# A change to a kernel

A Trainium2 kernel in raw Bass. Each change is traced through the code before it is run; then its result is given, and at the end why.

## The inputs

From the reference program:

~~~python
D_MODEL = 1024
BATCH = 1
SEQ = 256
DEPTH = 2
DEC_BATCH = 8
DEC_SEQ = 4
PAST_LEN = 2048
PAGE_SIZE = 128
MIX_WIDTH = D_MODEL
CONV_WIDTH = MIX_WIDTH // 2
CONV_K = 3
DN_HEADS = 4
DN_HEAD_DIM = (MIX_WIDTH - CONV_WIDTH) // DN_HEADS
DN_WIDTH = DN_HEADS * DN_HEAD_DIM
DN_CONV_K = 4
DN_CHUNK = 64
D_FF = 2816
N_EXPERTS = 8
TOP_K = 2
D_EXPERT = D_FF // 2
N_DENSE = (DEPTH + 1) // 2
N_MOE = DEPTH // 2
DEEPNORM_ALPHA = (2.0 * DEPTH) ** 0.25
DEEPNORM_BETA = (8.0 * DEPTH) ** -0.25
LN_EPS = 1e-5
RMS_EPS = 1e-6
OFF_CB = 0
OFF_CC = OFF_CB + CONV_WIDTH
OFF_CH = OFF_CC + CONV_WIDTH
OFF_QKV = OFF_CH + CONV_WIDTH
OFF_Z = OFF_QKV + 3 * DN_WIDTH
OFF_BETA = OFF_Z + DN_WIDTH
OFF_A = OFF_BETA + DN_HEADS
P_TOTAL = OFF_A + DN_HEADS
kernel_name = 'hymba_conv_gdn_deepnorm_adaln_step'
F32 = jnp.float32
_drawn_inputs = setup_inputs
def setup_inputs(seed: int = 0) -> dict:
    key = jax.random.key(seed)
    ks = jax.random.split(key, 32)
    nrm = jax.random.normal
    d = D_MODEL
    dt = jnp.exp(jax.random.uniform(ks[10], (DEPTH, DN_HEADS), F32, np.log(1e-3), np.log(1e-1)))
    return {
        'x_prompt': nrm(ks[0], (BATCH, SEQ, d), F32),
        'x_sample': nrm(ks[1], (DEC_BATCH, DEC_SEQ, d), F32),
        'state_conv': nrm(ks[2], (DEPTH, DEC_BATCH, CONV_K - 1, CONV_WIDTH), F32),
        'state_dn_conv': nrm(ks[3], (DEPTH, DEC_BATCH, DN_CONV_K - 1, 3 * DN_WIDTH), F32),
        'state_dn': 0.1 * nrm(ks[4], (DEPTH, DEC_BATCH, DN_HEADS, DN_HEAD_DIM, DN_HEAD_DIM), F32),
        'c_prompt': nrm(ks[5], (BATCH, d), F32),
        'c_sample': nrm(ks[6], (DEC_BATCH, d), F32),
        'w_in': nrm(ks[7], (DEPTH, d, P_TOTAL), F32) * d ** -0.5,
        'conv_w': nrm(ks[8], (DEPTH, CONV_K, CONV_WIDTH), F32) * CONV_K ** -0.5,
        'dn_conv_w': nrm(ks[9], (DEPTH, DN_CONV_K, 3 * DN_WIDTH), F32) * DN_CONV_K ** -0.5,
        'a_log': jnp.log(jax.random.uniform(ks[11], (DEPTH, DN_HEADS), F32, 1.0, 16.0)),
        'dt_bias': dt + jnp.log(-jnp.expm1(-dt)),
        'dn_norm_w': 1.0 + 0.02 * nrm(ks[12], (DEPTH, DN_HEAD_DIM), F32),
        'w_out': nrm(ks[13], (DEPTH, MIX_WIDTH, d), F32) * MIX_WIDTH ** -0.5 * DEEPNORM_BETA,
        'w_ada': nrm(ks[14], (DEPTH, d, 6 * d), F32) * d ** -0.5 * 0.2,
        'b_ada': 0.02 * nrm(ks[15], (DEPTH, 6 * d), F32),
        'ln_g': 1.0 + 0.02 * nrm(ks[16], (DEPTH, 2, d), F32),
        'ln_b': 0.02 * nrm(ks[17], (DEPTH, 2, d), F32),
        'w_ff_gate': nrm(ks[18], (N_DENSE, d, D_FF), F32) * d ** -0.5,
        'w_ff_up': nrm(ks[19], (N_DENSE, d, D_FF), F32) * d ** -0.5,
        'w_ff_down': nrm(ks[20], (N_DENSE, D_FF, d), F32) * D_FF ** -0.5 * DEEPNORM_BETA,
        'w_router': nrm(ks[21], (N_MOE, d, N_EXPERTS), F32) * d ** -0.5,
        'b_router': 0.01 * nrm(ks[22], (N_MOE, N_EXPERTS), F32),
        'w_exp_gate': nrm(ks[23], (N_MOE, N_EXPERTS, d, D_EXPERT), F32) * d ** -0.5,
        'w_exp_up': nrm(ks[24], (N_MOE, N_EXPERTS, d, D_EXPERT), F32) * d ** -0.5,
        'w_exp_down': nrm(ks[25], (N_MOE, N_EXPERTS, D_EXPERT, d), F32) * D_EXPERT ** -0.5 * DEEPNORM_BETA,
    }
def setup_inputs(seed=0):
    import zlib
    import numpy as np
    out = dict(_drawn_inputs(seed))
    spreads = {}
    factors = {'dn_norm_w': 7.359, 'b_router': 4.078}
    for name, (base, spread) in spreads.items():
        noise = np.random.default_rng([zlib.crc32(name.encode()), seed]).standard_normal(out[name].shape)
        drawn = base * np.exp(spread * noise) if base else spread * noise
        out[name] = jnp.asarray(drawn.astype(out[name].dtype))
    for name, factor in factors.items():
        out[name] = (out[name] * factor).astype(out[name].dtype)
    return out
~~~

## The kernel

This version passes the check below. Parts that the changes do not touch are left out, as marked.

~~~python
from contextlib import ExitStack
import concourse.bass as bass
from concourse import mybir
F32 = mybir.dt.float32
F32R = mybir.dt.float32r
ALU = mybir.AluOpType
ACT = mybir.ActivationFunctionType
AX_X = mybir.AxisListType.X
P = 128
D = 1024
KT = D // P
NP_ = 256
# ... lines 13 to 16 left out
DEPTH = 2
# ... lines 18 to 28 left out
FT = FF // P
# ... lines 30 to 32 left out
QTR = KT // 2
# ... lines 34 to 39 left out
BLK = 2048
RAW = 6
# ... lines 42 to 44 left out
ADA_CB = 6 * D // 512
# ... lines 46 to 50 left out
XUP = 2 * XCB
# ... lines 52 to 61 left out
SLOTS = []
# ... lines 63 to 127 left out
def paired(l, c):
    return (l, c // 4) == (0, 0)
def ada_ends(l, c):
    return c % 2 == 1 if paired(l, c) else c % 4 == 3
def steps_of():
    s = [('start',), ('params',)]
    ada = [(l, c) for l in range(DEPTH) for c in range(ADA_CB)]
    last = []
    def more_ada(n=1):
        for _ in range(n):
            if ada:
                a = ada.pop(0)
                if last:
                    s.append(('adaT', *last.pop()))
                s.append(('ada', *a))
                if ada_ends(*a):
                    last.append(a)
    def flush():
        if last:
            s.append(('adaT', *last.pop()))
    def tile(l, m, t):
        s.append(('pt', l, m, t))
    for l in range(DEPTH):
# ... lines 151 to 236 left out
        more_ada()
# ... lines 238 to 242 left out
        more_ada()
        solve('X', 32)
# ... lines 245 to 256 stand in the diff
        if l == 0:
            filler(2)
# ... lines 259 to 266 stand in the diff
        s += [('wh', l, 0), ('wl', l, 0)]
        if l == 0:
            more_ada()
            filler()
        filler()
        one('c2')
# ... lines 273 to 279 left out
        one('wc')
# ... lines 281 to 299 stand in the diff
            s += [('moe', l)]
    assert not ada and not last
    return s
STEPS = steps_of()
# ... lines 304 to 307 left out
def banks_of(step):
# ... lines 309 to 314 left out
    if k == 'ada':
# ... lines 316 to 354 left out
    if k == 'c2':
# ... lines 356 to 358 left out
    if k == 'lnm':
        return one(6, 7)
    return {}
def positions():
    n = m = a = 0
    out = []
    for s in STEPS:
        out.append((n, m, a))
        if s[0] == 'ada':
            n, a = n + 2, a + 2
        elif s[0] in ('pt', 'wo') and s[3] == 0:
            n, m = n + 1, m + (s[0] == 'wo')
        elif s[0] == 'ffn':
            n, m = n + FFN_BLOCKS, m + FFN_BLOCKS
    return out
DOWN_BANKS = ((0, 1), (7, 5))
UP_CB = FF // 256
UP_ROUNDS = UP_CB // 3
DOWN_K = [8, 8, 6]
FFN_BLOCKS = 2 * UP_CB + 12
POS = positions()
W_SLOT = {_s[:3]: _p[0] % RAW for _s, _p in zip(STEPS, POS) if _s[0] in ('pt', 'wo') and _s[3] == 0}
W_TURN = {_s[:3]: _p[0] // RAW for _s, _p in zip(STEPS, POS) if _s[0] in ('pt', 'wo') and _s[3] == 0}
W_SPLIT = {_s[:3]: _p[1] for _s, _p in zip(STEPS, POS) if _s[0] == 'wo' and _s[3] == 0}
SPLITS = []
for _s, (_n, _m, _a) in zip(STEPS, POS):
    if _s[0] == 'wo' and _s[3] == 0:
        SPLITS.append((_n, BLK))
# ... lines 387 to 402 stand in the diff
def half_of(m):
    return (m + 1) % SPLIT
THREE = [s[1:] for s in STEPS if s[0] == 'ts']
TILE_FULL = {}
ADDED = {}
C0_FULL = []
_f = [0] * 8
for _s in STEPS:
# ... lines 411 to 416 left out
    if _s[0] == 'wo':
        ADDED[_s[1:]] = _f[_s[3]]
# ... lines 419 to 448 left out
def rep(ap, at, n):
    a = ap.unsqueeze(at)
    shape = list(a.shape)
    shape[at] = n
    return a.broadcast_to(shape)
def program(nc, ins, outs, steps=None):
    steps = STEPS if steps is None else steps
    with ExitStack() as ctx:
# ... lines 457 to 459 left out
        def S(name):
            if name not in sems:
                sems[name] = ctx.enter_context(nc.semaphore(name))
            return sems[name]
        bank = [ctx.enter_context(nc.psum_tensor(f"bank{i}", [P, 512], F32)) for i in range(8)]
        full = [S(f"bank_full{i}") for i in range(8)]
        read = [S(f"bank_read{i}") for i in range(8)]
        raw = sb("raw", [P, RAW, BLK])
# ... lines 468 to 472 left out
        xT = sb("xT", [P, KT, N])
# ... lines 474 to 497 left out
        cT = sb("cT", [P, KT, 32])
# ... lines 499 to 507 left out
        base = nc.sbuf_base
        base = (base + 63) // 64 * 64
        limit = nc.sbuf_usable_end
        def at(name, off, shape, dt=F32):
# ... lines 512 to 523 left out
        TT_O = o; o += U
# ... lines 525 to 530 left out
        QD_O = o; o += 4 * P
# ... lines 532 to 594 left out
        XSQ = nc.alloc_sbuf_tensor_at("XSQ", [P, KT, N], F32, offset=ul_at)
        XSUM = at("XSUM", 2 * FT * N, [P, 2, N])
        MSQ = at("MSQ", TT_O + KT * N + 2 * N + 2 * NS + 2 * KT * (2 + NSEQ), [P, N])
        LNM = at("LNM", TT_O + KT * N, [P, N])
        LNR = at("LNR", TT_O + KT * N + N, [P, N])
# ... lines 600 to 606 left out
        WR = at("WR", QD_O, [P, KT, 32])
# ... lines 608 to 670 left out
        GSL = at_m("GSL", o, [P, len(SLOTS)]); o += len(SLOTS)
# ... lines 672 to 706 left out
        def _(sp):
# ... lines 708 to 720 left out
            def step(s, i, base):
# ... lines 722 to 747 left out
                elif k == 'ada':
                    l, c = s[1], s[2]
                    for half in range(2):
                        slot = (n + half) % RAW
# ... lines 752 to 828 left out
        def _(pool):
            count = [0]
            def then(ins_):
                count[0] += 1
                ins_.then_inc(S("pool_step"), 1)
                pool.wait_ge(S("pool_step"), count[0])
# ... lines 835 to 884 left out
            keep(v, [[NT, NSEQ]], NT - 1, -1)
# ... lines 886 to 913 stand in the diff
                    s4 = slice(4 * q, 4 * q + 4)
                    for h in range(H):
                        dec = EG[:, 4, h * NS:h * NS + NS].rearrange("p (s t) -> p s t", t=NT)[:, s4, NT - 1]
                        op = pool.tensor_tensor(SD[:, s4, h, :], SD[:, s4, h, :], rep(dec, 2, P), ALU.mult)
# ... lines 918 to 935 stand in the diff
                if base[b] + nth - 1 > 0:
# ... lines 937 to 966 left out
            def rest_block(g):
# ... lines 968 to 975 left out
                if b < SUP:
                    ci, up, half = b // 4, b // 2 % 2, b % 2
                    x_, to = UG[:, 4 * half:4 * half + 4, SLOTS[i][1]:SLOTS[i][1] + n_], 2 * up + 1
                    first, last = half == 0, half == 1
# ... lines 980 to 986 left out
                else:
                    h, q = DOWN[b - SUP]
                    x_, to = HRX[:, 4 * q:4 * q + kk, P:P + n_], (5 if h else 7)
                    first, last = q == 0, q == 2
# ... lines 991 to 1005 left out
            def sum_part(x, src, first=False, last=False):
                return pe.matmul(bank[6 + x][:, 0:N], ones[:, :], src, start=first, stop=last)
# ... lines 1008 to 1016 left out
            def spin(b, c, n):
                for _ in range(n):
                    pe.matmul(bank[b][:, c:c + P], ones[:, :], ident[:, :], start=True, stop=True)
            def ba_pair(l, q):
                pe.wait_ge(S("u_made"), QTR * 2 * l + q + 1)
# ... lines 1022 to 1026 left out
                return mm
            def sum_rows(src):
                for h in range(H):
                    mm = pe.matmul(bank[2][32 * h:32 * h + 32, 0:N], ones[:, 0:32], src[:, h, :], start=True, stop=True)
                return mm
            def step(s, i, base):
                n, m, a = POS[i]
                k = s[0]
                l = s[1] if len(s) > 1 else 0
                if k == 'start':
# ... lines 1037 to 1055 left out
                        mm = pe.transpose(bank[2][:, d * 9:d * 9 + 9], CSI[:, d * P:d * P + P], ident[0:9, 0:9])
                    mm.then_inc(full[2], 1)
                elif k == 'ada':
                    if a == 0:
                        pe.wait_ge(read[2], base[2])
                    c = s[2]
                    two = paired(l, c)
                    if c % (2 if two else 4) == 0:
                        fill(base, 4)
                    for half in range(2):
                        slot = (n + half) % RAW
                        pe.wait_ge(S(f"raw_full{slot}"), 16 * ((n + half) // RAW + 1))
                        if not two:
                            d = 2 * (c % 4) + half
                            for g in range(4):
                                mm = pe.matmul(bank[4][32 * g:32 * g + 32, :], cT[:, d, :], raw[:, slot, g * 512:g * 512 + 512],
                                               start=(d == 0), stop=(d == KT - 1))
                            mm.then_inc(S("ada_used"), 1)
                        elif half == 1:
                            for d in (0, 2):
                                for x in range(2):
                                    for y in range(2):
                                        at, w_ = 32 * (2 * x + y), raw[:, (n + x) % RAW, (d + y) * 512:(d + y) * 512 + 512]
                                        mm = pe.matmul(bank[4][at:at + 32, :], cT[:, c % 2 * 4 + d + y, :], w_,
                                                       start=(c % 2 == 0 and d == 0), stop=(c % 2 == 1 and d == 2))
                                    if d == 2:
                                        mm.then_inc(S("ada_used"), 1)
                        if half == 0 and (l, s[2]) == (0, 2):
                            turn_past(0, base)
                        elif half == 0 and (l, s[2]) == (0, 3):
                            pe.wait_ge(S("consts_made"), 1)
                            fill(base, 7)
                            ba_pair(0, 0)
                            ba_pair(0, 1)
                elif k == 'adaT':
# ... lines 1091 to 1094 left out
                    for j in range(4):
                        if paired(l, s[2]):
# ... lines 1097 to 1100 left out
                elif k == 'ba':
                    fill(base, 0)
                    slot = W_SLOT['pt', l, 0]
# ... lines 1104 to 1106 left out
                    for q in range(QTR):
# ... lines 1108 to 1111 left out
                        if q == 0:
                            pe.wait_ge(S(f"raw_full{slot}"), 16 * (W_TURN['pt', l, 0] + 1))
# ... lines 1114 to 1139 left out
                elif k in ('pt', 'pa'):
                    t = s[3]
                    slot = W_SLOT['pt', *s[1:3]]
# ... lines 1143 to 1361 left out
                elif k == 'on':
                    pe.wait_ge(S("o_squared"), l + 1)
# ... lines 1364 to 1371 left out
                elif k == 'lnm':
                    which = 2 * l + s[2]
                    fill(base, 6)
# ... lines 1375 to 1389 stand in the diff
                    sum_part(1, XSQ[:, 7, :], last=True).then_inc(full[7], 1)
                elif k == 'ffn':
                    for b in (0, 1, 2, 3, *DOWN_BANKS[1]):
                        fill(base, b)
                    def up_block(r, b, first):
# ... lines 1395 to 1398 left out
                        if not (first and c == 0):
                            pe.wait_ge(S("ffn_gate_read") if pair == 0 else S("ffn_up_read"), r * 3 + c)
                        if r == 0 and b == 0 and first:
                            s_ = half_of(m)
# ... lines 1403 to 1409 stand in the diff
                                        mm = mm3(bank[t][:, 0:N], wh[:, k, t * P:t * P + P], wl[:, k, t * P:t * P + P],
# ... lines 1411 to 1424 left out
                    for r in range(0, 2):
                        for c in range(2):
                            for q in range(3):
                                b = 3 * c + q
                                name, v = lo_of(m2 + b)
                                pe.wait_ge(S(name), r * 6 + v)
                                pe.wait_ge(S("h_split"), 4 * q + DOWN_K[q] // 2)
                                if q == 0:
                                    pe.wait_ge(S(f"down_read{c}"), r + 1)
                                for t in range(2):
                                    mm = tiles(None, DOWN_BANKS[c][t], t, m2 + b, DOWN_K[q], HH[:, 8 * q:8 * q + DOWN_K[q], :],
                                               HL[:, 8 * q:8 * q + DOWN_K[q], :], start=(q == 0), stop=(q == 2))
                                    if (r, c, q, t) == (1, 1, 2, 0):
                                        mm.then_inc(S("down6_made"), 1)
                                mm.then_inc(S("ffn_mm"), 1)
                elif k == 'moe':
# ... lines 1441 to 1455 left out
                    for q in range(QTR):
                        spin(5, 0, 11 if q == 0 else 3)
                        pe.wait_ge(S("u_made"), QTR * (2 * l + 1) + q + 1)
# ... lines 1459 to 1538 left out
                    for g in range(XFIRST[DENSE]):
# ... lines 1540 to 1558 left out
                        else:
                            cb = (b - XUP) // 2
# ... lines 1561 to 1649 left out
                    for g in range(XFIRST[DENSE], NX):
# ... lines 1651 to 1661 left out
                        if b < SUP:
                            ci, up, half = b // 4, b // 2 % 2, b % 2
# ... lines 1664 to 1707 left out
        def _(act):
# ... lines 1709 to 1714 left out
            def hi_part(m):
                n, cols = SPLITS[m]
                act.wait_ge(S(f"raw_full{n % RAW}"), 16 * (n // RAW + 1))
                act.activation(hi[half_of(m)][:, 0:cols], raw[:, n % RAW, 0:cols], ACT.Copy).then_inc(S("hi_made"), 1)
# ... lines 1719 to 1727 left out
            def scale_x(ab):
                for d in range(KT):
                    op = act.activation(xT[:, d, :], xT[:, d, :], ACT.Identity, bias=ab[:, 1, d:d + 1],
                                        scale=ab[:, 0, d:d + 1])
                op.then_inc(S("x_scaled"), 1)
            def squares(d, n_):
                act.activation(XSQ[:, d:d + n_, :], xT[:, d:d + n_, :], ACT.Square).then_inc(S("x_squared"), 1)
            def exps():
                act.preload_act_table_set("natural_log_exp_and_others")
            def rsqrt(dst, src_banks, base, scale, eps_col, name):
                b, = src_banks
                got(base, b)
                act.activation(dst, bank[b][:, 0:N], ACT.Ln, bias=eps[:, eps_col:eps_col + 1], scale=scale).then_inc(read[b], 1)
                act.wait_ge(read[b], base[b] + 1)
                act.activation(dst, dst, ACT.Exp, scale=-0.5).then_inc(S(name), 1)
            def step(s, i, base):
# ... lines 1744 to 1746 left out
                if k == 'start':
                    act.wait_ge(S("c_loaded"), 32)
                    act.activation(CSI[:, :], CIN[:, :], ACT.Silu).then_inc(S("c_silu"), 1)
                    for d in range(1, KT, 2):
                        got(base, d)
                        act.copy(xT[:, d, :], bank[d][:, 0:N]).then_inc(read[d], 1)
# ... lines 1753 to 1756 left out
                elif k == 'ada':
                    if ada_ends(l, s[2]):
                        act.wait_ge(S("ada_used"), a + 2)
                        if base[5] > 0:
                            act.wait_ge(full[5], base[5])
                        act.copy(adas[:, :], bank[4][:, :]).then_inc(read[4], 1)
# ... lines 1763 to 1771 stand in the diff
                                op = act.activation(U_[:, d, 0:NP_], xT[:, d, 0:NP_], ACT.Identity,
                                                    bias=UAB[:, 1, d, 0:1], scale=UAB[:, 0, d, 0:1])
                            op.then_inc(S("u_wide"), 1)
                        if which == 0:
                            if q == 0:
                                for d in ds:
                                    act.activation(UH[:, d, 0:NP_], xT[:, d, 0:NP_], ACT.Identity,
                                                   bias=UAB[:, 1, d, 0:1], scale=UAB[:, 0, d, 0:1])
                                act.wait_ge(S("u_made"), QTR * (which + 1) + q + 1)
                                act.activation(UH[:, 0:2, NP_:N], U_[:, 0:2, NP_:N], ACT.Copy).then_inc(S("uh_made"), 1)
                            else:
                                act.wait_ge(S("u_made"), QTR * (which + 1) + q + 1)
# ... lines 1784 to 1791 stand in the diff
                        act.wait_ge(S("u_made"), QTR * (2 * l + 1) + q + 1)
# ... lines 1793 to 1796 left out
                elif k == 'xs':
                    act.wait_ge(S("u_made"), QTR * (2 * l + 1))
                    if l == 0:
                        act.activation(xT[:, :, :], xT[:, :, :], ACT.Copy, scale=ALPHA).then_inc(S("x_scaled"), 1)
                    else:
                        scale_x(XAM)
                elif k == 'ba':
                    got(base, 7)
                    act.copy(pb[:, 0:N - NS], bank[7][:, 0:NP_])
                    act.copy(pb[:, NP_:NP_ + P].rearrange("p (h t) -> p h t", h=H), rep(bank[7][:, NP_:N], 1, H)).then_inc(read[7], 1)
# ... lines 1807 to 1823 left out
                elif k == 'ts':
                    j = THREE.index(s[1:])
                    n_ = next(p[0] for x, p in zip(STEPS, POS) if x == ('pt', *s[1:3], 0))
                    act.wait_ge(S(f"raw_full{n_ % RAW}"), 16 * (n_ // RAW + 1))
# ... lines 1828 to 1920 left out
                elif k == 'tokk' or k == 'tokv':
# ... lines 1922 to 1924 left out
                    for q, b in enumerate((2, 3, 6) if k == 'tokk' else (7, 2, 3)):
                        got(base, b)
                        for x, u in enumerate([4 * q + y for y in range(4)] if q < 2 else [8]):
                            mm = act.activation(dst[:, u, :], bank[b][:, x * P:x * P + P], ACT.Copy,
                                                scale=small[:, sc + u:sc + u + 1])
# ... lines 1930 to 1936 left out
                elif k == 'wt':
                    got(base, 2)
                    act.activation(WT[:, :, :], bank[2][:, :], ACT.Copy, scale=-1.0).then_inc(read[2], 1)
# ... lines 1940 to 1945 left out
                elif k == 'c2':
# ... lines 1947 to 1950 left out
                    act.activation(SQO[:, :, :], OT[:, :, :], ACT.Square).then_inc(S("o_squared"), 1)
# ... lines 1952 to 1965 left out
                elif k == 'lnm':
# ... lines 1967 to 1970 left out
                        act.wait_ge(S("x_added"), 2)
# ... lines 1972 to 1982 stand in the diff
                elif k == 'ffn':
                    def after(r, b):
                        act.wait_ge(S("ffn_mm"), r * 6 + (b + 1))
                        hb = m + b + 2
                        act.wait_ge(S(f"raw_full{(n + b + 2) % RAW}"), r * 16 + 16 * ((n + b + 2) // RAW + 1))
                        act.activation(hi[half_of(hb)][:, :], raw[:, (n + b + 2) % RAW, :], ACT.Copy).then_inc(S("hi_made"), 1)
# ... lines 1989 to 2005 left out
                    for b in range(2 * UP_CB, FFN_BLOCKS):
# ... lines 2007 to 2012 left out
                        if x in (3, 6, 9):
                            q = x // 3 - 1
                            act.wait_ge(S(f"down_read{q % 2}"), q // 2 + 2)
                            squares(2 * q, 2)
                elif k == 'moe':
# ... lines 2018 to 2067 left out
                    for g in range(XFIRST[DENSE], NX):
# ... lines 2069 to 2103 left out
                        if r == NE - 2 and b in (2, 4, 6, 8):
# ... lines 2105 to 2108 left out
                            else:
                                n_ = CAPS[NE - 1]
                                act.activation(G7[0:n_, (j - 2) * 512:(j - 1) * 512], bank[3][0:n_, :], ACT.Copy,
                                               scale=GSL[0:n_, len(SLOTS) - 1:len(SLOTS)]).then_inc(read[3], 1)
# ... lines 2113 to 2132 left out
                    for c in range(3):
                        n_ = Y_ROWS[c]
                        act.wait_ge(S("y_made"), c + 1)
                        act.activation(RS[0:n_, c:c + 1], MV[0:n_, c, 1:2], ACT.Ln, bias=eps[0:n_, 0:1]).then_inc(S("ln_rstd"), 1)
                        act.wait_ge(S("ln_rstd"), 2 * DEPTH - 1 + 2 * c + 1)
                        act.activation(RS[0:n_, c:c + 1], RS[0:n_, c:c + 1], ACT.Exp, scale=-0.5).then_inc(S("ln_rstd"), 1)
# ... lines 2139 to 2146 left out
        def _(dve):
            count = [0]
            count_u = [0]
            def then(ins_):
                count[0] += 1
                ins_.then_inc(S("dve_step"), 1)
                dve.wait_ge(S("dve_step"), count[0])
# ... lines 2154 to 2158 left out
            def add_scaled(src, d, l, g, tmp):
# ... lines 2160 to 2162 left out
                then(dve.tensor_tensor(tmp.rearrange("p (s t) -> p s t", s=NSEQ),
                                       src[:, NP_:N].rearrange("p (s t) -> p s t", s=NSEQ),
                                       rep(gate[:, 1:], 2, NT), ALU.mult))
                return dve.tensor_tensor(xT[:, d, NP_:N], tmp, xT[:, d, NP_:N], ALU.add)
            def centre(q):
                v = xT[:, 2 * q:2 * q + 2, :]
                dve.tensor_tensor(v, v, rep(LNM[:, :], 1, 2), ALU.subtract).then_inc(S("norm_dve"), 1)
            def make_u(U, fac, add, q, wide=True):
                d = slice(2 * q, 2 * q + 2)
                v = U[:, d, NP_:N].rearrange("p k (s t) -> p k s t", s=NSEQ)
                xs = xT[:, d, NP_:N].rearrange("p k (s t) -> p k s t", s=NSEQ)
                dve.tensor_tensor(v, xs, rep(fac[:, d, 1:], 3, NT), ALU.mult).then_inc(S("u_scaled"), 1)
                count_u[0] += 1
                for d_ in (2 * q, 2 * q + 1) if wide else ():
                    dve.tensor_scalar(U[:, d_, 0:NP_], xT[:, d_, 0:NP_], fac[:, d_, 0:1], add[:, d_, 0:1],
# ... lines 2178 to 2183 stand in the diff
                dve.tensor_tensor(UL[:, v, :], U32[:, v, :], UH[:, v, :].bitcast(F32), ALU.subtract).then_inc(S("u_split"), 1)
            def w_low(l, d, x):
                dve.wait_ge(S("w_hi"), KT * l + W_HI.index(d) + 1)
                dve.tensor_tensor(WIL[:, d, :], x, WIH[:, d, :].bitcast(F32), ALU.subtract).then_inc(S("w_split"), 1)
            def low(n, m, r, b):
# ... lines 2189 to 2191 left out
                dve.tensor_tensor(lo[s_][:, 0:cols], raw[:, (n + b) % RAW, 0:cols],
                                  hi[s_][:, 0:cols].bitcast(F32), ALU.subtract).then_inc(S("lo_made"), 1)
# ... lines 2194 to 2198 left out
            def step(s, i, base):
# ... lines 2200 to 2203 left out
                if k == 'start':
                    for d in range(0, KT, 2):
                        got(base, d)
                        dve.tensor_copy(xT[:, d, :], bank[d][:, 0:N]).then_inc(read[d], 1)
                elif k == 'params':
# ... lines 2209 to 2221 left out
                    dve.tensor_copy(cT[:, :, 0:9], bank[2][:, 0:72].rearrange("p (k j) -> p k j", j=9)).then_inc(read[2], 1)
# ... lines 2223 to 2264 left out
                elif k == 'gb':
                    dve.wait_ge(S("gate_exps"), 2 * l + 1)
                    then(dve.tensor_scalar(w(96), w(96), 1.0, None, ALU.add))
                    then(dve.reciprocal(w(208), w(96)))
                    dve.wait_ge(S("gate_exps"), 2 * l + 2)
                    then(dve.scalar_tensor_tensor(w(80), w(48), 0.0, w(128), ALU.max, ALU.add))
                    then(dve.tensor_tensor(w(64), w(80), par[:, 1, l, :], ALU.mult))
                    dve.tensor_tensor(GU[:, 0:8, :], rep(tri[:, :], 1, 8), rep(small[:, 64:72], 2, P), ALU.mult)
                    dve.tensor_scalar(GU[:, 8, :], tri4[:, :], small[:, 72:73], None, ALU.mult).then_inc(S("g_made"), 1)
                elif k in ('pt', 'wo'):
                    t = s[3]
                    b = t
                    if k == 'wo':
# ... lines 2278 to 2283 stand in the diff
                        last = add_scaled(bank[b], 2 * s[2] + t, l, 2, WTM[:, t, :])
# ... lines 2285 to 2288 left out
                    else:
                        what, blk_ = W_IN[s[2]]
                        if what == 'h':
                            j = (blk_ - 4) * 2 + t
                            got(base, b)
                            for x, (dst, sl) in enumerate(zip(halves(CH[:, j, :], CK - 1), (slice(0, NP_), slice(NP_, N)))):
# ... lines 2295 to 2400 left out
                elif k == 'ts':
                    j = THREE.index(s[1:])
                    slot = W_SLOT['pt', *s[1:3]]
# ... lines 2404 to 2528 left out
                elif k == 'sa':
# ... lines 2530 to 2532 left out
                    for h, b in enumerate((2, 3, 6, 7)):
                        dve.wait_ge(full[b], base[b])
                        v = SD[:, s4, h, :]
                        dve.tensor_tensor(v, v, bank[b][:, :].rearrange("p (s t) -> p s t", t=P), ALU.add).then_inc(read[b], 1)
# ... lines 2537 to 2550 left out
                elif k == 'lnm':
# ... lines 2552 to 2558 left out
                    dve.tensor_tensor(UAB[:, 0, :, :], sc_, rep(g_, 2, 1 + NSEQ), ALU.mult)
                    then(dve.tensor_tensor(UAB[:, 1, :, :], sc_, rep(b_, 2, 1 + NSEQ), ALU.mult))
                    dve.tensor_tensor(UAB[:, 1, :, :], UAB[:, 1, :, :], mod[:, l2, sh:sh + KT, :], ALU.add).then_inc(S("norm_dve"), 1)
                    xab = XAB if s2 else XAM
                    dve.tensor_scalar(xab[:, 0, :], g_, ALPHA, None, ALU.mult)
# ... lines 2564 to 2583 stand in the diff
                        if l == 1:
                            dve.wait_ge(S("sd_stored"), 32)
                            dve.wait_ge(S("sp_stored"), 32)
                    def scale(q):
# ... lines 2588 to 2604 stand in the diff
                    dve.wait_ge(S("sd_stored"), 16)
                    dve.wait_ge(S("sp_stored"), 16)
                    def finish(r, c):
# ... lines 2608 to 2620 left out
                        dve.tensor_tensor(HL[:, bass.ds(j * 2, 2), :], HF[:, :, :], HH[:, bass.ds(j * 2, 2), :].bitcast(F32),
                                          ALU.subtract).then_inc(S("h_split"), 1)
                    for c in range(2):
                        dve.nop().then_inc(S(f"down_read{c}"), 1)
# ... lines 2625 to 2630 left out
                        finish(0, c)
                    for cb in range(4):
# ... lines 2633 to 2638 stand in the diff
                            dve.wait_ge(S("ffn_mm"), 2 * UP_CB + 3 * cb + 3)
                        for t in range(2):
                            if (cb, t) == (3, 1):
                                dve.wait_ge(S("ffn_mm"), 2 * UP_CB + 3 * cb + 3)
                            last = add_scaled(bank[DOWN_BANKS[cb % 2][t]], 2 * cb + t, l, 5, WTM2[:, t, :])
                            if (cb, t) == (3, 0):
                                last.then_inc(S("x_added"), 1)
                        last.then_inc(S(f"down_read{cb % 2}"), 1)
                    dve.wait_ge(S("down_read1"), 3)
                    dve.nop().then_inc(S("x_added"), 1)
                elif k == 'moe':
# ... lines 2650 to 2662 left out
                    dve.tensor_tensor(PR[:, :, :], lg, rep(top, 2, NE), ALU.subtract).then_inc(S("logits_shifted"), 1)
# ... lines 2664 to 2668 left out
                    def ut_lo(x):
                        dve.wait_ge(S("uth_made"), x + 1)
                        v = slice(x // NTT * 512, x // NTT * 512 + 512)
                        dve.tensor_tensor(UTL[:, x % NTT, v], bank[x][0:TT, :], UTH[:, x % NTT, v].bitcast(F32),
                                          ALU.subtract).then_inc(S("utl_made"), 1)
# ... lines 2674 to 2728 left out
                    for g in range(XFIRST[DENSE]):
# ... lines 2730 to 2747 left out
                        elif b >= XUP and b % 2 == 1:
                            cb = (b - XUP) // 2
# ... lines 2750 to 2871 left out
~~~

## The check

Each version is built for the chip and then run in the instruction-level simulator with its race detector on. The run must end, and the outputs must be finite and agree with the reference within bounds. A version can fail by a data race, a semaphore race, a deadlock, NaN or inf, wrong values, a read of memory that it has not written, or a refusal by the build. The simulator fills memory that was never written with NaN and refuses most reads of bytes that still belong to an earlier tile.

## Change 1, to the kernel above

~~~diff
--- before.py
+++ after.py
@@ -245,12 +245,9 @@
         one('v8')
         filler()
         solve('Y', 32)
-        if l == 0:
-            more_ada()
+        more_ada()
         solve('X', 64)
         filler()
-        if l == 0:
-            more_ada()
         solve('Y', 64)
         filler()
         one('tokv')
@@ -259,8 +256,6 @@
         filler()
         one('wt')
         filler()
-        if l == 0:
-            more_ada()
         one('c0')
         filler()
         one('c1')
@@ -281,19 +276,22 @@
         s += [('wh', l, 1), ('su', l, 0), ('sm', l, 0), ('wl', l, 1)]
         s += [('wo', l, 0, 0), ('wo', l, 0, 1), ('wh', l, 2), ('wl', l, 2)]
         s += [('wo', l, 1, 0), ('sa', l, 0), ('wo', l, 1, 1), ('wh', l, 3), ('wl', l, 3)]
-        if l == 0:
-            more_ada()
+        more_ada()
         s += [('su', l, 1), ('sm', l, 1), ('wo', l, 2, 0), ('sa', l, 1), ('wo', l, 2, 1)]
         more_ada()
         one('sd_out')
         s.append(('wo', l, 3, 0))
-        flush()
+        if l > 0:
+            flush()
         s += [('wo', l, 3, 1), ('lnm', l, 0)]
         if l == 0:
-            more_ada(2)
+            more_ada()
         s += [('nu', l, 0), ('u', l, 1)]
         if l == 0:
-            s += [('ffn', l), ('lnm', l, 1)]
+            s.append(('ffn', l))
+            more_ada()
+            flush()
+            s.append(('lnm', l, 1))
             more_ada()
             s.append(('nu', l, 1))
         else:
@@ -387,16 +385,11 @@
     if _s[0] == 'ffn':
         SPLITS += [(_n + _b, BLK) for _b in range(2 * UP_CB)]
         SPLITS += [(_n + 2 * UP_CB + _b, DOWN_K[_b % 3] * 256) for _b in range(12)]
-NORM_POOL = (1, 2)
-DVE_DOES = ("uab", "mean", "centre0", "var", "centre1", "scale0", "centre3", "scale3")
-POOL_DOES = ("sum", "sum_squares", "centre2", "scale1", "scale2")
-ACT_DOES = ("mean_squared", "log")
+NORM_DVE = ("sum", "sum_squares", "uab", "mean", "centre0", "centre1", "var", "centre2",
+            "scale0", "scale1", "centre3", "scale2", "scale3")
+NORM_ACT = ("mean_squared", "log")
 def norm_count(does, which, what):
     return len(does) * which + does.index(what) + 1
-def normed(which, q):
-    if q in NORM_POOL:
-        return "norm_pool", norm_count(POOL_DOES, which, f"scale{q}")
-    return "norm_dve", norm_count(DVE_DOES, which, f"scale{q}")
 F0 = next(p[1] for t, p in zip(STEPS, POS) if t[0] == 'ffn')
 def lo_of(m):
     return "lo_made", m + 1
@@ -886,28 +879,6 @@
             then(pool.memset(eps[:, 0:1], LN_EPS))
             then(pool.memset(eps[:, 1:2], RMS_EPS))
             pool.memset(eps[:, 2:3], 1.0).then_inc(S("consts_made"), 1)
-            def sum_pair(which, q):
-                for x, src in enumerate((xT, XSQ)):
-                    if x == 1:
-                        pool.wait_ge(S("x_squared"), 5 * which + q + 1)
-                    for d in ((2 * q, 2 * q + 1) if q else (1,)):
-                        op = pool.tensor_tensor(XSUM[:, x, :], src[:, 0, :] if d == 1 else XSUM[:, x, :], src[:, d, :], ALU.add)
-                        if d < 5:
-                            then(op)
-                    if q == 2:
-                        op.then_inc(S("norm_pool"), 1)
-            def norm_part(which):
-                c2, (a, b) = 2, NORM_POOL
-                pool.wait_ge(S("norm_dve"), norm_count(DVE_DOES, which, "mean"))
-                v = xT[:, 2 * c2:2 * c2 + 2, :]
-                pool.tensor_tensor(v, v, rep(LNM[:, :], 1, 2), ALU.subtract).then_inc(S("norm_pool"), 1)
-                pool.wait_ge(S("ln_rstd"), which + 1)
-                pool.wait_ge(S("norm_dve"), norm_count(DVE_DOES, which, "centre1"))
-                v = xT[:, 2 * a:2 * a + 2, :]
-                pool.tensor_tensor(v, v, rep(LNR[:, :], 1, 2), ALU.mult).then_inc(S("norm_pool"), 1)
-                pool.wait_ge(S("norm_pool"), norm_count(POOL_DOES, which, "centre2"))
-                v = xT[:, 2 * b:2 * b + 2, :]
-                pool.tensor_tensor(v, v, rep(LNR[:, :], 1, 2), ALU.mult).then_inc(S("norm_pool"), 1)
             for l in range(DEPTH):
                 pool.wait_ge(full[3], C0_FULL[l])
                 for q in range(2):
@@ -918,18 +889,8 @@
                     op.then_inc(S("sd_decayed"), 1)
                 pool.wait_ge(S("o_squared"), l + 1)
                 pool.tensor_tensor(OT[:, :, :], OT[:, :, :], Z[:, :, :], ALU.mult).then_inc(S("o_z"), 1)
-                if l == DEPTH - 1:
-                    pool.memset(WR[:, :, :], 0.0).then_inc(S("router_cleared"), 1)
-                for q in range(3):
-                    pool.wait_ge(read[0], ADDED[l, q, 0])
-                    pool.wait_ge(read[1], ADDED[l, q, 1])
-                    sum_pair(2 * l, q)
-                norm_part(2 * l)
-                if l == 0:
-                    for q in range(3):
-                        pool.wait_ge(S(f"down_read{q % 2}"), q // 2 + 2)
-                        sum_pair(1, q)
-                    norm_part(1)
+            pool.wait_ge(S("o_squared"), DEPTH)
+            pool.memset(WR[:, :, :], 0.0).then_inc(S("router_cleared"), 1)
         @block.tensor
         def _(pe):
             def fill(base, b, nth=1):
@@ -1375,15 +1336,17 @@
                     fill(base, 7)
                     if s[2] == 1:
                         pe.wait_ge(S("x_added"), 2)
-                    pe.wait_ge(S("norm_pool"), norm_count(POOL_DOES, which, "sum"))
+                    pe.wait_ge(S("norm_dve"), norm_count(NORM_DVE, which, "sum"))
                     sum_part(0, XSUM[:, 0, :], first=True)
+                    sum_part(0, XSUM[:, 1, :])
                     if s[2] == 0:
                         pe.wait_ge(read[0], base[0])
                     sum_part(0, xT[:, 6, :])
                     pe.wait_ge(S("x_added"), (1, 3, 4)[which])
                     sum_part(0, xT[:, 7, :], last=True).then_inc(full[6], 1)
-                    pe.wait_ge(S("norm_pool"), norm_count(POOL_DOES, which, "sum_squares"))
-                    sum_part(1, XSUM[:, 1, :], first=True)
+                    pe.wait_ge(S("norm_dve"), norm_count(NORM_DVE, which, "sum_squares"))
+                    sum_part(1, XSQ[:, 0, :], first=True)
+                    sum_part(1, XSQ[:, 1, :])
                     pe.wait_ge(S("x_squared"), 5 * which + 4)
                     sum_part(1, XSQ[:, 6, :])
                     pe.wait_ge(S("x_squared"), 5 * which + 5)
@@ -1403,7 +1366,7 @@
                             wh = hi[s_][:, :].rearrange("p (k n) -> p k n", k=KT)
                             wl = lo[s_][:, :].rearrange("p (k n) -> p k n", k=KT)
                             for q in range(QTR):
-                                spin(3, 0, 5 if q == 0 else 1)
+                                spin(3, 0, 11 if q == 0 else 2)
                                 pe.wait_ge(S("u_split"), QTR * l + q + 1)
                                 for t in range(2):
                                     for k in (2 * q, 2 * q + 1):
@@ -1763,9 +1726,9 @@
                 elif k == 'nu':
                     which = 2 * l + s[2]
                     U_ = U32 if s[2] == 0 else UM
-                    act.wait_ge(S("norm_dve"), norm_count(DVE_DOES, which, "uab"))
+                    act.wait_ge(S("norm_dve"), norm_count(NORM_DVE, which, "uab"))
                     for q in range(QTR):
-                        act.wait_ge(S(normed(which, q)[0]), normed(which, q)[1])
+                        act.wait_ge(S("norm_dve"), norm_count(NORM_DVE, which, f"scale{q}"))
                         ds = (2 * q, 2 * q + 1)
                         if q > 0:
                             for d in ds:
@@ -1784,8 +1747,6 @@
                                 act.wait_ge(S("u_wide"), 3 * which + q)
                                 act.activation(UH[:, 2 * q:2 * q + 2, :], U_[:, 2 * q:2 * q + 2, :],
                                                ACT.Copy).then_inc(S("uh_made"), 1)
-                            if q == 1:
-                                hi_part(m + 1)
                 elif k == 'u' and s == ('u', 1, 1):
                     act.wait_ge(S("u_wide"), 3 * (2 * l + 1))
                     for q in range(QTR):
@@ -1972,11 +1933,13 @@
                     squares(6, 1)
                     act.wait_ge(S("x_added"), (1, 3, 4)[which])
                     squares(7, 1)
-                    act.wait_ge(S("norm_dve"), norm_count(DVE_DOES, which, "mean"))
+                    if which == 0:
+                        hi_part(m + 1)
+                    act.wait_ge(S("norm_dve"), norm_count(NORM_DVE, which, "mean"))
                     act.activation(MSQ[:, :], LNM[:, :], ACT.Square).then_inc(S("norm_act"), 1)
-                    act.wait_ge(S("norm_dve"), norm_count(DVE_DOES, which, "var"))
+                    act.wait_ge(S("norm_dve"), norm_count(NORM_DVE, which, "var"))
                     act.activation(LNR[:, :], LNR[:, :], ACT.Ln, bias=eps[:, 0:1]).then_inc(S("norm_act"), 1)
-                    act.wait_ge(S("norm_act"), norm_count(ACT_DOES, which, "log"))
+                    act.wait_ge(S("norm_act"), norm_count(NORM_ACT, which, "log"))
                     act.activation(LNR[:, :], LNR[:, :], ACT.Exp, scale=-0.5).then_inc(S("ln_rstd"), 1)
                     if s[2] == 1:
                         past_in(l + 1)
@@ -2178,6 +2141,17 @@
                                       ALU.mult, ALU.add)
                 dve.wait_ge(S("u_scaled"), count_u[0])
                 dve.tensor_tensor(v, v, rep(add[:, d, 1:], 3, NT), ALU.add).then_inc(S("u_made"), 1)
+            def add_up(which, q):
+                v = slice(2 * q, 2 * q + 2)
+                op = dve.tensor_tensor(XSUM[:, :, :], xT[:, 0:2, :] if q == 1 else XSUM[:, :, :], xT[:, v, :], ALU.add)
+                if q == 2:
+                    op.then_inc(S("norm_dve"), 1)
+                dve.wait_ge(S("x_squared"), 5 * which + q + 1)
+                op = dve.tensor_tensor(XSQ[:, 0:2, :], XSQ[:, 0:2, :], XSQ[:, v, :], ALU.add)
+                if q == 2:
+                    op.then_inc(S("norm_dve"), 1)
+                else:
+                    then(op)
             def u_low(l, q):
                 dve.wait_ge(S("uh_made"), QTR * l + q + 1)
                 v = slice(2 * q, 2 * q + 2)
@@ -2278,6 +2252,10 @@
                         dve.wait_ge(read[5], base[5])
                         if s == ('wo', 0, 3, 0):
                             low(SPLITS[m + 1][0], m + 1, 0, 0)
+                        if s[2] > 1 and t == 1:
+                            dve.wait_ge(read[0], base[0])
+                            dve.wait_ge(read[1], base[1])
+                            add_up(2 * l, s[2] - 1)
                         got(base, b)
                         if s[2] == 0 and t == 0:
                             dve.wait_ge(S("x_scaled"), 2 * l + 1)
@@ -2564,20 +2542,21 @@
                     dve.tensor_scalar(xab[:, 1, :], b_, ALPHA, None, ALU.mult)
                     got(base, 6)
                     dve.tensor_scalar(LNM[:, :], bank[6][:, 0:N], 1.0 / D, None, ALU.mult).then_inc(S("norm_dve"), 1)
-                    dve.wait_ge(S("norm_dve"), norm_count(DVE_DOES, which, "mean"))
+                    dve.wait_ge(S("norm_dve"), norm_count(NORM_DVE, which, "mean"))
                     dve.nop().then_inc(read[6], 1)
                     centre(0)
+                    centre(1)
                     got(base, 7)
-                    dve.wait_ge(S("norm_act"), norm_count(ACT_DOES, which, "mean_squared"))
+                    dve.wait_ge(S("norm_act"), norm_count(NORM_ACT, which, "mean_squared"))
                     dve.scalar_tensor_tensor(LNR[:, :], bank[7][:, 0:N], 1.0 / D, MSQ[:, :], ALU.mult,
                                              ALU.subtract).then_inc(S("norm_dve"), 1)
-                    centre(1)
-                    dve.wait_ge(S("norm_dve"), norm_count(DVE_DOES, which, "var"))
+                    centre(2)
+                    dve.wait_ge(S("norm_dve"), norm_count(NORM_DVE, which, "var"))
                     dve.nop().then_inc(read[7], 1)
                 elif k == 'nu':
                     which = 2 * l + s[2]
                     s2 = (which + 1) % 2
-                    dve.wait_ge(S("norm_dve"), norm_count(DVE_DOES, which, "centre1"))
+                    dve.wait_ge(S("norm_dve"), norm_count(NORM_DVE, which, "centre2"))
                     dve.wait_ge(S("ln_rstd"), which + 1)
                     if s2 == 1:
                         dve.wait_ge(S("nsc_stored"), 32 * (l + 1))
@@ -2588,17 +2567,26 @@
                         v = xT[:, 2 * q:2 * q + 2, :]
                         dve.tensor_tensor(v, v, rep(LNR[:, :], 1, 2), ALU.mult).then_inc(S("norm_dve"), 1)
                     U_ = UM if s2 == 0 else U32
-                    scale(0)
-                    for q in range(QTR):
-                        dve.wait_ge(S(normed(which, q)[0]), normed(which, q)[1])
+                    def make(q):
+                        dve.wait_ge(S("norm_dve"), norm_count(NORM_DVE, which, f"scale{q}"))
                         make_u(U_, UAB[:, 0, :, :], UAB[:, 1, :, :], q, wide=(q == 0))
-                        if q == 1:
-                            centre(3)
+                    def lower(q):
                         if which == 0:
                             u_low(l, q)
-                        if q == 1:
-                            dve.wait_ge(S("norm_dve"), norm_count(DVE_DOES, which, "centre3"))
-                            scale(3)
+                    scale(0)
+                    make(0)
+                    scale(1)
+                    lower(0)
+                    make(1)
+                    centre(3)
+                    lower(1)
+                    scale(2)
+                    make(2)
+                    dve.wait_ge(S("norm_dve"), norm_count(NORM_DVE, which, "centre3"))
+                    scale(3)
+                    lower(2)
+                    make(3)
+                    lower(3)
                     if which == 0:
                         low(SPLITS[m][0], m, 0, 1)
                 elif k == 'ffn':
@@ -2633,6 +2621,10 @@
                         for b in range(2 * UP_CB + 3 * cb + 1, min(2 * UP_CB + 3 * cb + 4, FFN_BLOCKS)):
                             if b > 2 * UP_CB + 1:
                                 low(n, m, 0, b)
+                        if cb > 1:
+                            for x in range(2):
+                                dve.wait_ge(S(f"down_read{x}"), 3 if (cb, x) == (3, 0) else 2)
+                            add_up(1, cb - 1)
                         if cb == 3:
                             dve.wait_ge(S("down6_made"), 1)
                         else:
~~~

### Trace

1. The diff, in order.
- `steps_of`: layer 0 loses `ada` steps before `c0`, after `solve('X', 64)`, and one after `lnm`. It gains one plus `flush()` between `ffn` and `lnm(0,1)`. Layer 1 gains two. The flush before `wo(l,3,1)` is now for l > 0 only.
- `POOL_DOES`, `DVE_DOES` and `normed` become `NORM_DVE`, 13 names. `ACT_DOES` is renamed.
- Pool: `sum_pair` and `norm_part` are removed. The `WR` memset moves after the loop.
- PE `lnm`: four operands for each sum, the first two now read from `XSUM[0]` and `XSUM[1]`, or from `XSQ[0]` and `XSQ[1]`. Spins change to 11/2.
- ACT: `nu` waits on `norm_dve`. `hi_part(m+1)` moves to `lnm`.
- DVE: `add_up` in `wo` and `ffn`, `centre2` in `lnm`, and a hand-written order in `nu`.

2. Ada counts. `assert not ada and not last` needs 24 steps. Layer 0 changes by -3 and +1, layer 1 by +2, so the number of calls is unchanged. Taking the old count as exactly 24, the old order had 16 by `lnm(0,0)`, with its adaT flushed. The new one has 14 by `lnm(0,0)`, 15 before `ffn`, 16 after it, and 17 after `lnm(0,1)`. The three l=1 calls from `solve('Y', 32)` on are 22, 23 and 24, flushed after `wo(1,3,0)`. Step 12 ends group (0,8..11), transposed at 13, before `lnm(0,0)`. Step 20 is (1,7), transposed at 21, before `wo` of layer 1 uses its gate. Step 16 is (1,3), and `flush()` puts `adaT(1,3)` ahead of `lnm(0,1)`, which needs it. The data arrive in time.

3. Does the `norm_dve` order match its list? `add_up(.,2)` gives sum and sum_squares. `lnm` gives uab, mean, centre0, centre1, var, centre2. `nu` gives scale0, scale1, centre3, scale2, scale3. That is 13 in list order, all from one engine. For which=1, sum is 14. It matches.

4. `add_up` arithmetic. q=1: `XSUM = xT[0:2] + xT[2:4]`. q=2: `XSUM += xT[4:6]`. `XSQ[0:2]` takes tiles 2..3, then 4..5. PE adds the two halves plus tiles 6 and 7, so all eight are counted once. The first `XSUM` add carries no increment. The following `XSQ` add is waited on by `then(op)`, and VectorE is strict FIFO, so q=2 reads a finished `XSUM`. In `wo` the reads of `xT` follow waits on `read[0]` and `read[1]`. At s[2]=2, t=1 those cover tiles 0..3; at s[2]=3 they cover 4 and 5.

5. `add_up` in `ffn`. `down_read0` is 1 after the nop, 2 after cb=0, and 3 after cb=2. `down_read1` is 1, then 2 after cb=1. At cb=2 the waits are 2 and 2, covering tiles 0..3. At cb=3 they are 3 and 2, covering tiles 4 and 5. `x_squared` must reach 7, then 8. ACT makes these at x=6 and x=9, waiting for `down_read1` >= 2 and `down_read0` >= 3, both earlier than the DVE wait. No cycle appears. ACT lines 2007 to 2012 are left out, as are the lines placing its squares in `wo`.

6. Pool removal. The deleted waits guarded only Pool's own sums, centring and scales. `WR` is cleared after `o_squared` reaches DEPTH, as the old l=1 position did. PE's `XSUM` and `XSQ` reads wait for sum and sum_squares. All new DVE operands are F32 in SBUF.

7. `hi_part(m+1)` in `lnm`. It overwrites a hi half that `wo(0,3,·)` may have used. ACT has just waited for `x_added` >= 1, which DVE posts after consuming the last `wo` result, so PE has finished with that half. The raw block is the ffn's second. Six blocks earlier is ada 14's first half, used before `wo(0,3,0)`. No hang there.

8. `nu` on DVE. `centre(3)` precedes its wait and `scale(3)`. scale1 and scale2 follow the `nu` entry wait for centre2, which also covers centre1. `make(q)` waits for scale q. ACT's waits follow the same names. Sound.

9. Bank 4 across `ffn`. Ada 13 to 15 accumulate before, ada 16 after. `ffn` fills 0, 1, 2, 3, 7 and 5, with spins on 3. `lnm` uses 6 and 7. Bank 4 is left alone, and the old order also kept a group open over `ffn`.

10. Bank 5 after `ffn`. `DOWN_BANKS[1]` is (7, 5), so the last down product, cb=3 t=1, lies in bank 5. The adaT output also goes to bank 5: ACT waits `full[5], base[5]` before reusing `adas`, and `wo` on DVE waits `read[5], base[5]` before using a gate. What orders the adaT writes after DVE's last bank 5 read? That read is `add_scaled(bank[DOWN_BANKS[cb % 2][t]], ...)`, followed by `last.then_inc(S(f"down_read{cb % 2}"), 1)`, making `down_read1` 3, and then the nop raising `x_added` to 3. Neither is `read[5]`.

11. Who waits for those? `lnm(0,1)` on PE has `pe.wait_ge(S("x_added"), 2)` right after `fill(base, 7)`, which shows `read[7]` does not cover the ffn reads. It then waits for `x_added` >= 3. In the old order every adaT after `ffn` came after that wait. Now PE goes from the last `ffn_mm` to `ada(1,3)`, then adaT, and only then `lnm`.

12. Is there an indirect order? `ada(1,3)` has c%4 = 3, so no fill; its waits are on `raw_full`. The raw slots depend on ffn blocks already consumed, whose DVE `low` calls precede the cb=3 reads. ACT copies bank 4 after `ada_used`, and `full[5]` is raised by PE. ACT's printed ffn waits reach only `down_read0` >= 3, which is cb=2. None passes through DVE's cb=3, t=1. The adaT lines 1091 to 1094 are left out but unchanged, and for `adaT(1,3)` the old order needed only a fill and the `adas` wait there.

13. Consequence: a PE write and a DVE read of bank 5 are unordered. The Trainium skill's PSUM page says an overlap of TensorE write and VectorE read in one bank and quadrant is a collision with no arbitration. In time, PE's eight ada matmuls and the ACT copy probably let DVE finish first, so values may come out right, but nothing enforces it.

14. Weighing: sums, counts and schedule hold up. The moved `flush()` removes the only visible protection of bank 5. The forecast is a data race reported there. The doubt is a hidden wait in adaT or a hidden `read[5]` increment in `ffn`.

Verdict before the run: it fails with a data race (chance of passing: 21 in 100).

### Result

The version failed with a data race.

~~~text
PsumBankConflict: PSUM bank conflict (core 0): PE WRITE(bank5) and the earlier DVE READ(bank5) both use PSUM bank 5, partitions 0-31, and nothing orders them: the earlier instruction is DVE instruction #456 and engine PE is only synchronized with DVE instructions through #449.
Prior Instruction I-13370 : DVE TensorTensor out=[dt.float32@WTM2_122_set+32:[[64, 128], [1, 32]]] in=[dt.float32@bank5_set+256:[[512, 128], [1, 32]], dt.float32@mod_set+424:[[864, 128], [1, 8], [0, 4]]] op=AluOpType.mult  update:S[dve_step]++1
Current Instruction I-4799 :  PE Matmult wait:S[bank_read5]>=10 out=[dt.float32@bank5_set:[[512, 128], [1, 128]]] in=[dt.float32@ident_set:[[128, 128], [1, 128]], dt.float32@adas_set:[[512, 128], [1, 128]]] start_tensor_calc=True stop_tensor_calc=True is_transpose=True tile_size=(128, 128) tile_position=(0, 0) 
~~~

## Trying a fix

Steps 9 to 13 found it. The current `PE Matmult` into `bank5`, waiting for `bank_read5` >= 10, is `adaT(1,3)`; the prior DVE #456 reads `bank5` in `add_scaled` into `WTM2`. PE, synchronized through #449, needs `down_read1` >= 3, posted after that read.

~~~diff
--- before.py
+++ after.py
@@ -1050,4 +1050,6 @@
                             ba_pair(0, 1)
                 elif k == 'adaT':
+                    if (l, s[2]) == (1, 3):
+                        pe.wait_ge(S("down_read1"), 3)
                     pe.wait_ge(read[4], base[4])
                     if base[5] == 0:
~~~

The nop, cb=1 and cb=3 make `down_read1` exactly 3, and the last follows the bank 5 read, so the transposes come after it. All `ffn_mm` increments that DVE needs precede this PE wait, and ACT's squares do not need `adaT`, so no cycle is visible. Bank 7 keeps its `x_added` wait in `lnm`. The risk is a second fault in the moved sums or left-out lines, hidden by this one. Chance of passing: 77 in 100.

The patched version passed the check.

The run confirms that the `down_read1` wait orders the transposes of `adaT(1,3)` after DVE's last bank 5 read; the patched version was not run on a chip. The patch cures the fault and leaves the moved `flush()` in place. It gives up the overlap of these transposes, and of the `lnm(0,1)` sums behind them on PE, with DVE's add of the last down product.

## Why change 1 failed

The rule comes from the message, and the Trainium skill's PSUM page agrees: a TensorE write overlapping a VectorE read of one bank and quadrant is a collision with no arbitration. Before the change no adaT stood between `ffn` and PE's `x_added` waits in `lnm(0,1)`. Whether the two overlap on a chip is not run: eight ada matmuls and an ACT copy come first, but nothing enforces the order.

The trace in hindsight. The forecast was right. Steps 10 to 12 decided it, and they hold. Recounted: 15 ada steps before `ffn` and the 16th, (1,3), after it; 13 names in `NORM_DVE`, so sum for which=1 is 14; `x_squared` 7 and 8; eight ada matmuls. Step 10 rested on the left-out adaT lines, and the message settles that doubt. Step 7 leaned on left-out lines for the half count and the `x_added` increment; the patched version passed with that move in it. Step 13's timing is a guess that is not run.

To carry over. When a step that writes a PSUM bank is moved next to a phase that uses the same bank, check that some wait ahead of the write, direct or through other engines, can be met only after that phase's last read of the bank; here the reader signalled `down_read1` and `x_added` while the writer waited on `bank_read5`.
